# A change to a kernel

A Trainium2 kernel in raw Bass. Each change is traced through the code before it is run; then its result is given, and at the end why.

## The inputs

From the reference program:

~~~python
D_MODEL = 1024
BATCH = 1
SEQ = 256
DEPTH = 1
D_RNN = 1024
RNN_BLOCKS = 8
RNN_BLOCK_W = D_RNN // RNN_BLOCKS
CONV_W = 4
LRU_C = 8.0
N_HEADS = 8
HEAD_DIM = 128
D_ATTN = N_HEADS * HEAD_DIM
ROT_DIM = HEAD_DIM // 4
ROPE_THETA = 500000.0
DILATED_GROUPS = ((128, 1), (512, 4), (2048, 16))
NEG_INF = -1e30
IN_WIDTHS = (D_RNN, D_RNN, D_ATTN, D_ATTN, D_ATTN, D_ATTN, D_MODEL, D_MODEL)
D_IN = sum(IN_WIDTHS)
IN_SPLITS = [int(s) for s in np.cumsum(IN_WIDTHS)[:-1]]
NORM_EPS = 1e-6
DEPTH_2 = 2
PLE_DIM = 256
D_FF = 2816
EPS = 1e-6
ROPE_THETA_2 = 10000.0
RET_THETA = 10000.0
N_NORMS = 7
A_HEADS = 4
A_DK = 128
A_DV = 128
A_CHUNK = 64
B_Q_HEADS = 8
B_KV_HEADS = 2
B_HEAD_DIM = 64
B_WINDOW = 128
B_BLOCK = 128
C_HEADS = 4
C_DK = 256
C_DV = 512
C_CHUNK = 128
N_EVEN = (DEPTH_2 + 1) // 2
N_ODD = DEPTH_2 // 2
A_KW = A_HEADS * A_DK
A_VW = A_HEADS * A_DV
B_QW = B_Q_HEADS * B_HEAD_DIM
B_KW = B_KV_HEADS * B_HEAD_DIM
EVEN_IN = 2 * A_KW + 2 * A_VW + B_QW + 2 * B_KW
def setup_inputs(seed=0):
    out = dict(first_inputs(seed))
    for name, value in second_inputs(seed + 1).items():
        if name != "x":
            out[name + "_2"] = value
    return out
def setup_inputs(seed=0):
    import zlib
    import numpy as np
    out = dict(_drawn_inputs(seed))
    spreads = {}
    factors = {'g_norm': 8.0,
     'b_mod': 4.484,
     'b_gate': 27.388,
     'conv_b': 7.419,
     'b_a': 63.762,
     'b_x': 50.495,
     'hgrn_lb_2': 6.031}
    for name, (base, spread) in spreads.items():
        noise = np.random.default_rng([zlib.crc32(name.encode()), seed]).standard_normal(out[name].shape)
        drawn = base * np.exp(spread * noise) if base else spread * noise
        out[name] = __import__('jax').numpy.asarray(drawn.astype(out[name].dtype))
    for name, factor in factors.items():
        out[name] = (out[name] * factor).astype(out[name].dtype)
    return out
~~~

## The kernel

This version passes the check below. Parts that the changes do not touch are left out, as marked.

~~~python
import math
from contextlib import ExitStack
import numpy as np
import concourse.bass as bass
from concourse import mybir
from concourse.alu_op_type import AluOpType as ALU
F32 = mybir.dt.float32
F32R = mybir.dt.float32r
I32 = mybir.dt.int32
ACT = mybir.ActivationFunctionType
AX_X = mybir.AxisListType.X
P = 128
SEQ, D = 256, 1024
TOK = SEQ // P
KC = D // P
UNIT = 2048
RING = 4
BANK = 512
EPS = 1e-6
NEG = -1e30
HEADS, HD = 8, 128
ROT1 = HD // 4
CONV_W = 4
# ... lines 24 to 30 stand in the diff
B_HEADS, B_HD, B_KV = 8, 64, 2
C_HEADS, C_DK, C_DV = 4, 256, 512
FREQ1, FREQB, FREQC = ROT1 // 2, B_HD // 2, C_DK // 2
FREQS = FREQ1 + FREQB + FREQC
ROPE1 = slice(0, FREQ1)
ROPEB = slice(FREQ1, FREQ1 + FREQB)
ROPEC = slice(FREQ1 + FREQB, FREQS)
# ... lines 38 to 75 left out
def build(nc, io):
    with ExitStack() as ctx:
        def sem(name):
            return ctx.enter_context(nc.semaphore(name))
        base = [(nc.sbuf_usable_end - nc.sbuf_bytes_remaining + 31) // 32 * 32]
        def placed(name, shape, dtype, at):
            return nc.alloc_sbuf_tensor_at(name, shape, dtype, offset=at)
        def sb(name, shape, dtype=F32):
            at = base[0]
            base[0] += (4 * int(np.prod(shape[1:])) + 31) // 32 * 32
            assert base[0] <= nc.sbuf_usable_end, (name, base[0], nc.sbuf_usable_end)
            return placed(name, shape, dtype, at)
        raw = sb("raw", [P, RING, UNIT])
        whi = sb("whi", [P, RING, UNIT], F32R)
        wlo = sb("wlo", [P, RING, UNIT], F32R)
# ... lines 91 to 98 stand in the diff
        bgate = placed("bgate", [P, 2 * D], F32, g_at)
        sin_t = sb("sin_t", [P, TOK, FREQS])
        cos_t = sb("cos_t", [P, TOK, FREQS])
        c_act = sb("c_act", [P, KC])
        mod = sb("mod", [P, 16])
        scale_g = sb("scale_g", [P, KC])
        sp8 = sb("sp8", [P, KC])
        nsp8 = sb("nsp8", [P, KC])
# ... lines 107 to 113 left out
        pre_rs = sb("pre_rs", [P, TOK])
        ss = sb("ss", [P, 4])
# ... lines 116 to 184 left out
              placed("pp1", [P, TOK, D], F32, pp1_at)]
        hid_hi = sb("hid_hi", [P, FF_CHUNKS, SEQ], F32R)
        hid_lo = sb("hid_lo", [P, FF_CHUNKS, SEQ], F32R)
# ... lines 188 to 193 stand in the diff
        kk = sb("kk", [P, A_HEADS, SEQ])
        qsT = sb("qsT", [P, A_HEADS, SEQ])
        rope_at = base[0]
# ... lines 197 to 233 left out
        acc = [ctx.enter_context(nc.psum_tensor(f"acc{t}", [P, 2 * BANK], F32)) for t in range(TOK)]
        turn = ctx.enter_context(nc.psum_tensor("turn", [P, 2, BANK], F32))
        aux = ctx.enter_context(nc.psum_tensor("aux", [P, 2, BANK], F32))
# ... lines 237 to 246 left out
        unit_used = sem("unit_used")
# ... lines 248 to 256 left out
        first_sums = sem("first_sums")
        mix_ready = sem("mix_ready")
        acc_free = [sem(f"acc_free{t}") for t in range(TOK)]
        turned = [sem(f"turned{i}") for i in range(2)]
        moved = [sem(f"moved{i}") for i in range(2)]
        fed_hi = sem("fed_hi")
        staged_act, staged_dve = sem("staged_act"), sem("staged_dve")
        ss_ready, rstd_ready = sem("ss_ready"), sem("rstd_ready")
        pre_sums, pre_rstd = sem("pre_sums"), sem("pre_rstd")
        half_sums, embed_half = sem("half_sums"), sem("embed_half")
        normed = sem("normed")
# ... lines 268 to 285 left out
        silu_done = sem("silu_done")
# ... lines 287 to 291 left out
        sink_in, sink_exp = sem("sink_in"), sem("sink_exp")
        even_consts, swa_scored, swa_max, swa_p = sem("even_consts"), sem("swa_scored"), sem("swa_max"), sem("swa_p")
# ... lines 294 to 299 stand in the diff
            return slice(P * t, P * t + P)
        def wait_rest(engine, u, it=None):
            engine.wait_ge(lo_ready, u + 1 if it is None else it * RING + (u + 1))
        def mod_source(half, r):
            pair, part = r // 2, slice(D * (r % 2), D * (r % 2) + D)
# ... lines 305 to 309 left out
        def mod_count(half, r):
            return half * len(MOD_DVE[0]) + MOD_DVE[half].index(r) + 1
# ... lines 312 to 324 stand in the diff
                    n["u"] += 1
                    if u >= U_TOTAL:
                        return
                    more = 0 if it is None else it
                    act.wait_ge(loaded[u % RING], more * 16 + 16 * (loads_of(u) // RING + 1))
                    if u < RING:
                        act.wait_ge(mod_columns, min(u + 1, 2))
                        act.wait_ge(mod_used, mod_count(0, 2 * u + 1))
                    else:
                        act.wait_ge(unit_used, more * RING + (u - RING + 1))
                    act.activation(whi[:, u % RING, :], raw[:, u % RING, :], ACT.Copy).then_inc(hi_ready, 1)
            def sums(t, units=RING, it=None):
                n["e"][t] += 1
                if t == 0:
                    n["first"] += 1
                    act.wait_ge(first_sums, n["first"] if it is None else it + n["first"])
                else:
                    n["used"] += units
                    act.wait_ge(unit_used, n["used"] if it is None else it * RING + n["used"])
            def mix():
                n["mix"] += 1
                act.wait_ge(mix_ready, n["mix"])
            def square_sum(src, junk):
                i = n["ss"] % 4
                n["ss"] += 1
                act.activation(junk, src, ACT.Square, accum_out=ss[:, i:i + 1]).then_inc(ss_ready, 1)
            def pre_square(t, junk):
                act.activation(junk, h[:, t, :], ACT.Square, accum_out=pre_ss[:, t:t + 1]).then_inc(pre_sums, 1)
            def pre_scale(t):
                n["pre"] += 1
                act.wait_ge(pre_rstd, n["pre"])
            def next_turn(it=None):
                b, k = n["tb"] % 2, n["tb"] // 2
                n["tb"] += 1
                act.wait_ge(turned[b], (0 if it is None else it) + (k + 1))
                return b
# ... lines 361 to 403 left out
            def block1_sums(g, t):
# ... lines 405 to 417 left out
                elif g in (G_GR, G_GA):
                    sums(t)
                    act.wait_ge(acc_free[t], n["e"][t])
                    dst = sgr if g == G_GR else sga
# ... lines 422 to 432 left out
            def block1_turned(g, t):
                if g in (G_Q, G_K):
                    n["tb"] += 1
                    b = next_turn()
                    dst = qT if g == G_Q else kT
                    act.activation(dst[:, 4:8, lanes(t)], turn[:, b, :].rearrange("p (c s) -> p c s", c=4),
                                   ACT.Copy).then_inc(moved[b], 1)
                elif g in (G_XZ0, G_XZ1):
# ... lines 441 to 446 left out
                    if t == TOK - 1:
# ... lines 448 to 450 left out
                        for c in range(4):
                            f = 4 * half + c
                            act.activation(xc[:, c, :], xr[:, c, CONV_W - 1:], ACT.Identity,
                                           bias=cols[:, COL["conv_b"] + f:COL["conv_b"] + f + 1],
                                           scale=cols[:, COL["conv_w"] + 8 * (CONV_W - 1) + f:
# ... lines 456 to 458 left out
            def gates(half, which):
# ... lines 460 to 470 left out
                if which == 1:
# ... lines 472 to 475 left out
                    for c in range(4):
                        act.activation(xr[:, c, CONV_W - 1:], rg[:, c, :], ACT.Tanh,
                                       scale=sp8[:, 4 * half + c:4 * half + c + 1]).then_inc(tanh_done, 1)
            def decays(half):
                act.wait_ge(tanh_done, 4 * half + 4)
                for c in range(4):
                    act.activation(rg[:, c, :], rg[:, c, :], ACT.Exp,
                                   scale=nsp8[:, 4 * half + c:4 * half + c + 1]).then_inc(
# ... lines 484 to 495 left out
            for s in range(SLOTS + 1):
# ... lines 497 to 515 left out
                if s == TABLES_SLOT:
                    for table, ready in ((sin_t, 1), (cos_t, 2)):
                        act.wait_ge(angles_ready, ready)
# ... lines 519 to 537 left out
                if s == GATEB_SLOT + 2:
                    act.wait_ge(rnn_out, 2)
                    act.wait_ge(gateb_ready, 1)
                    act.activation(gate_b[:, :].rearrange("p (b n) -> p b n", b=2), aux[:, :, :], ACT.Copy)\
                        .then_inc(gateb_moved, 1)
            def embed(layer):
                act.wait_ge(ple_loaded, 16 * (layer + 1))
                act.activation(pT_hi[layer][:, :, :], pT[layer][:, :, :], ACT.Copy).then_inc(ple_hi, 1)
            def ffn(second, layer):
                def silu(t, it=None):
# ... lines 548 to 559 stand in the diff
                    act.dma_start(bias_b[:, :], io["bias_b"]).then_inc(even_loaded, 16)
                    act.dma_start(mask_a[:, :], io["mask_a"]).then_inc(even_loaded, 16)
                    act.dma_start(reset_a[:, :], io["reset_a"].partition_broadcast(P)).then_inc(even_loaded, 16)
# ... lines 563 to 568 left out
                feed(feed_hi, 1)
# ... lines 570 to 578 left out
                load_gains(gpost, io["norm_g"][layer, 5:6, :] if second else io["norm_g"][layer, 1:2, :],
                           post_loaded)
                if not second:
                    load_gains(gpre, io["norm_g"][layer, 2:3, :], pre_loaded)
                elif layer == 0:
                    load_gains(gpre, io["norm_g"][1, 0:1, :], pre_loaded)
                if not late:
                    for t in range(TOK):
# ... lines 587 to 622 stand in the diff
                    if t == 0:
                        hi()
                        feed(feed_hi, 0)
                    if not second:
                        after_h()
                        pre_square(t, sgl[:, :, :, :].rearrange("p t i n -> p (t i n)"))
                    if t == 0:
                        hi(3)
            def embedding(layer):
                junk = hid[:, :, :, :].rearrange("p t i n -> p (t i n)")
                halves = [slice(0, BANK), slice(BANK, D)]
                def gate_half(half):
                    act.activation(xn[:, 1, halves[half]], acc[1][:, halves[half]], ACT.Sigmoid).then_inc(ple_gate, 1)
                def square_half(half):
                    n["ple"] += 1
                    act.wait_ge(ple_mul, n["ple"])
# ... lines 639 to 645 left out
                act.activation(xn[:, 0, :], acc[0][:, :], ACT.Sigmoid).then_inc(ple_gate, 1)
                n["ple"] += 1
                act.wait_ge(ple_mul, n["ple"])
# ... lines 649 to 680 left out
            def even():
# ... lines 682 to 684 left out
                turns0 = n["tb"] + 2
# ... lines 686 to 695 left out
                def evacuate_swa(t):
                    pre_scale(t)
                    sums(t, units=3)
                    act.activation(vb[:, t, :], acc[t][:, BANK + P:BANK + 2 * P], ACT.Identity,
                                   scale=pre_rs[:, t:t + 1]).then_inc(v_ready, 1)
                    act.activation(xn[:, t, 0:BANK + P], acc[t][:, 0:BANK + P], ACT.Identity,
                                   scale=pre_rs[:, t:t + 1]).then_inc(acc_free[t], 1)
                def forget_query(t):
                    sums(t)
                    act.activation(xn[:, t, 0:BANK], acc[t][:, 0:BANK], ACT.Identity,
                                   scale=pre_rs[:, t:t + 1]).then_inc(staged_act, 1)
                    act.activation(xn[:, t, BANK:D], acc[t][:, BANK:D], ACT.Identity,
                                   scale=pre_rs[:, t:t + 1]).then_inc(acc_free[t], 1)
# ... lines 709 to 714 left out
                def probs(k):
                    act.wait_ge(swa_max, k + 1)
                    for j in range(2):
                        i, s = k + 4 * j, 2 * (k % 2) + j
                        act.activation(s2[:, s, 0:P], aux[:, j, 0:P], ACT.Exp, bias=nm[:, i, 0:1],
                                       scale=B_HD ** -0.5, accum_out=den[:, i, 0:1])
                        last = act.activation(s2[:, s, P:], aux[:, j, P:3 * P], ACT.Exp, bias=nm[:, i, 1:2],
                                              scale=B_HD ** -0.5, accum_out=den[:, i, 1:2])
# ... lines 723 to 731 left out
                def fed(name, chunk, t):
# ... lines 733 to 921 left out
        def _(pool):
# ... lines 923 to 967 left out
            for layer in range(2):
                norms()
                if layer == 0:
                    pool.wait_ge(even_loaded, 16 * 5)
                    for t in range(TOK):
                        pool.wait_ge(silu_ready, t + 1)
                        pool.tensor_tensor(sga2[:, t, :, :], sga2[:, t, :, :],
                                           onorm_a[:, :].rearrange("p (o d) -> p o d", o=1)
                                           .to_broadcast([P, A_HEADS, P]), ALU.mult).then_inc(gated, 1)
                    for t in range(TOK):
                        rstd_heads(t, A_HEADS, P)
                else:
                    pool.wait_ge(odd_loaded, 16 * 2)
                    for pair in range(2):
                        for t in range(TOK):
                            pool.wait_ge(acc_free[t], gates_at[TOK * pair + t])
                            part = sgc[:, t, 2 * pair:2 * pair + 2, :]
                            pool.tensor_tensor(part, part, onorm_c[:, :].rearrange("p (o d) -> p o d", o=1)
                                               .to_broadcast([P, 2, C_DV]), ALU.mult).then_inc(gated, 1)
# ... lines 987 to 989 left out
                norms(pre=False)
# ... lines 991 to 994 left out
                if layer == 0:
                    rstd_pre(1)
# ... lines 997 to 1003 stand in the diff
            def settle():
                dve.wait_ge(dve_step, n["step"])
            def lo(times=1, it=None):
                for _ in range(times):
                    u = n["u"]
                    n["u"] += 1
                    if u >= U_TOTAL:
                        return
                    dve.wait_ge(hi_ready, u + 1 if it is None else it * RING + (u + 1))
                    dve.tensor_tensor(wlo[:, u % RING, :], raw[:, u % RING, :],
                                      whi[:, u % RING, :].bitcast(F32), ALU.subtract).then_inc(lo_ready, 1)
            def sums(t, units=RING, it=None):
                n["e"][t] += 1
                if t == 0:
                    n["first"] += 1
                    dve.wait_ge(first_sums, n["first"] if it is None else it + n["first"])
                else:
                    n["used"] += units
                    dve.wait_ge(unit_used, n["used"] if it is None else it * RING + n["used"])
            def no_sums(t, units=RING):
                n["e"][t] += 1
                n["first" if t == 0 else "used"] += 1 if t == 0 else units
            def next_turn(it=None):
                b, k = n["tb"] % 2, n["tb"] // 2
                n["tb"] += 1
                dve.wait_ge(turned[b], k + 1 if it is None else it + (k + 1))
                return b
            def take(dst, b=None, columns=4 * P, groups=4):
                b = next_turn()
                src = turn[:, b, 0:columns]
                dve.tensor_copy(dst, src.rearrange("p (c s) -> p c s", c=groups) if groups > 1 else src)\
                    .then_inc(moved[b], 1)
                return b, (n["tb"] - 1) // 2 + 1
# ... lines 1037 to 1050 left out
            def pre(t, half):
# ... lines 1052 to 1063 left out
            def add_out(t, out, next_norm):
                r = next_rstd()
                for half in range(2):
                    ins = dve.scalar_tensor_tensor(h[:, t, halves[half]], out[:, halves[half]], r, h[:, t, halves[half]],
# ... lines 1068 to 1098 left out
            def mod_products(half, rows):
                dst, kinds = mod_part[:, D * half:D * half + D], ((0, BANK), (BANK, D))
# ... lines 1101 to 1113 left out
            def mod_begun(half):
# ... lines 1115 to 1117 left out
                for i in range(len(MOD_PE[half])):
                    at = 2 * KC * half + KC * i
                    ins = dve.tensor_tensor(by_kind(mod[:, :], half),
# ... lines 1121 to 1300 left out
            def conv(half, tap):
                dve.wait_ge(conv_begun, 4 * half + 4)
                for c in range(4):
                    f = COL["conv_w"] + 8 * tap + 4 * half + c
                    ins = dve.scalar_tensor_tensor(xc[:, c, :], xr[:, c, tap:tap + SEQ], cols[:, f:f + 1],
# ... lines 1306 to 1378 left out
            for s in range(SLOTS + 1):
# ... lines 1380 to 1425 left out
                if s in MOD2_UNITS:
# ... lines 1427 to 1429 left out
                    for c in range(2):
                        ins = dve.scalar_tensor_tensor(gate_part[:, :], raw[:, r, D * c:D * c + D],
                                                       c_act[:, 2 * r + c:2 * r + c + 1], gate_part[:, :],
                                                       ALU.mult, ALU.add)
# ... lines 1434 to 1439 left out
            def embed(layer):
                dve.wait_ge(ple_hi, layer + 1)
# ... lines 1442 to 1463 stand in the diff
                elif not second:
# ... lines 1465 to 1497 stand in the diff
                    add_out(t, xn[:, t, :], not second)
                    if t == 0:
                        feed(feed_lo, feed_hi, 0)
                        lo(RING)
            embed_rs = []
            def embedded_rows():
                mark(dve.tensor_tensor(pp[0][:, 1, :], pp[0][:, 1, :], gpost[:, :], ALU.mult))
                settle()
                dve.scalar_tensor_tensor(h[:, 1, :], pp[0][:, 1, :], embed_rs[0], h[:, 1, :], ALU.mult, ALU.add)\
                    .then_inc(h_ready, 1)
                n["h"] += 1
            def embedding(layer):
                gained = sgl[:, :, :, :].rearrange("p t i n -> p (t i n)")
                def embed(t, part):
                    n["ple"] += 1
                    dve.wait_ge(ple_gate, n["ple"])
# ... lines 1514 to 1516 left out
                def gains():
                    dve.wait_ge(pre_loaded, 16 * (n["pre"] + 1))
                    mark(dve.tensor_tensor(gained, h[:, 1, :], gpre[:, :], ALU.mult))
                    dve.wait_ge(post_loaded, 16 * (n["post"] + 1))
                    mark(dve.tensor_tensor(gains2[:, :], gpost[:, :], gpre[:, :], ALU.mult))
                def next_rows():
                    dve.wait_ge(ple_mul, n["ple"])
# ... lines 1524 to 1531 left out
                def scaled(t, part, last):
                    dve.wait_ge(ple_mul, n["ple"])
                    ins = dve.tensor_tensor(pp[layer][:, t, part], xn[:, t, part], gpost[:, part], ALU.mult)
# ... lines 1535 to 1568 left out
            def mixer_end(units):
                for t in range(TOK):
                    sums(t, units)
                    scale_out(t, acc[t][:, :], xn[:, t, :])
                    add_out(t, xn[:, t, :], True)
                    if t == 0:
                        feed(feed_lo, feed_hi, 0)
                        lo(RING)
            def even():
                mark(dve.memset(att_a[:, :, :], 0.0))
                dve.wait_ge(even_loaded, 16 * 5)
                mark(dve.tensor_scalar(nsink[:, :], sink_b[:, :], -1.0, None, ALU.mult))
# ... lines 1581 to 1587 stand in the diff
                    dve.wait_ge(turned[use % 2], use // 2 + 1)
                    return use % 2
                def turned_in(name, dst, columns=4 * P):
                    b = arrived(name)
                    src = turn[:, b, 0:columns]
                    dve.tensor_copy(dst, src.rearrange("p (c s) -> p c s", c=4) if columns > P else src)\
                        .then_inc(moved[b], 1)
                def fed(name, chunk, t):
                    b = arrived(name)
                    n["fed"] += 1
                    dve.wait_ge(fed_hi, n["fed"])
                    part = (slice(None), slice(chunk, chunk + 4), lanes(t))
                    dve.tensor_tensor(feed_lo[part], turn[:, b, :].rearrange("p (c s) -> p c s", c=4),
                                      feed_hi[part].bitcast(F32), ALU.subtract).then_inc(moved[b], 1)
# ... lines 1602 to 1723 left out
                for t in range(TOK):
                    dve.wait_ge(rstdm_ready, t + 1)
                    for a in range(A_HEADS):
                        ins = dve.scalar_tensor_tensor(ymix[:, t, P * a:P * a + P], aux[:, t, P * a:P * a + P],
# ... lines 1728 to 1747 left out
            def odd():
# ... lines 1749 to 1758 left out
                def gate_out(k):
# ... lines 1760 to 1762 left out
                    for e in range(2):
                        y = sgc[:, t, 2 * pair + e, :]
                        ins = dve.scalar_tensor_tensor(y, aux[:, e, :], rsm[:, k, e:e + 1], y, ALU.mult, ALU.mult)
# ... lines 1766 to 1769 left out
                for s in range(8 * ODD_O1 + 2):
# ... lines 1771 to 1793 left out
                    if s in ODD_TURNS and j != 4:
                        take((qcT if s < 15 else kcT)[:, 0:4, lanes(ODD_TURNS[s])])
                        n["tb"] += 1
# ... lines 1797 to 1802 left out
            odd()
            ffn(True, 1)
# ... lines 1805 to 1811 stand in the diff
                n["e"][t] += 1
            def three(out, xh, xl, wh, wl, first, last):
                pe.matmul(out, xh, wh, start=first, stop=False)
                pe.matmul(out, xh, wl, start=False, stop=False)
                return pe.matmul(out, xl, wh, start=False, stop=last)
            def wide(u, i, t):
# ... lines 1818 to 1840 left out
            def unit(u, t, it=None):
                if t == 0:
                    wait_rest(pe, u, it)
            def ends(ins, t, last):
                if t == 1:
                    ins.then_inc(unit_used, 1)
                elif last:
                    ins.then_inc(first_sums, 1)
            def turns(parts, it=None):
                b, k = n["tb"] % 2, n["tb"] // 2
                n["tb"] += 1
                if k:
                    pe.wait_ge(moved[b], k if it is None else it + k)
                for i, part in enumerate(parts):
                    last = pe.transpose(turn[:, b, P * i:P * i + P], part, ident[:, :])
                last.then_inc(turned[b], 1)
            def all_moved(it=None):
                for use in (n["tb"] - 1, n["tb"] - 2):
                    pe.wait_ge(moved[use % 2], use // 2 + 1 if it is None else it + (use // 2 + 1))
# ... lines 1860 to 1865 left out
            def feed_normed(rows):
                for half in (rows[:, 0:BANK], rows[:, BANK:D]):
                    n["normed"] += 1
                    pe.wait_ge(normed, n["normed"])
                    turns(chunks(half))
            def hooked(count, i, t):
                return i == (count - 2 if count == RING and t == 1 else count - 1)
            def group_wide(kinds, hooks, it=None):
                u0 = n["u"]
                n["u"] += len(kinds)
                for t in range(TOK):
                    ready(t, it)
                    for i, kind in enumerate(kinds):
                        if hooked(len(kinds), i, t):
                            hooks[t]()
                        unit(u0 + i, t, it)
                        ins = wide(u0 + i, i, t) if kind == "wide" else narrow(u0 + i, t)
                        ends(ins, t, i == len(kinds) - 1)
                    if t == 0 and len(kinds) and hooks[2] is not None:
                        hooks[2]()
            def group_deep(count, xh, xl, chunk, first, last, hooks):
                u0 = n["u"]
                n["u"] += count
                for t in range(TOK):
                    if first:
                        ready(t)
                    for i in range(count):
                        if hooked(count, i, t) and hooks[t] is not None:
                            hooks[t]()
                        unit(u0 + i, t)
                        ins = deep(u0 + i, i, t, xh, xl, chunk + 2 * i, first and i == 0, last and i == count - 1)
                        ends(ins, t, last and i == count - 1)
                    if t == 0 and hooks[2] is not None:
                        hooks[2]()
            def mod_column(half, i):
                r = MOD_PE[half][i]
                pe.wait_ge(mod_loaded[4 * half + r // 2], 16)
                for f in range(KC):
                    at = 2 * KC * half + KC * i + f
# ... lines 1905 to 1907 left out
            def mod_sums(half):
                pe.wait_ge(shift_part, half + 1)
                for f in range(KC):
                    if f == KC // 2:
                        pe.wait_ge(mod_used, mod_count(half, KC - 1))
                    at = KC * half + f
# ... lines 1914 to 2013 left out
            for s in range(4, SLOTS):
# ... lines 2015 to 2044 left out
                if i == 0:
                    ready(t)
                    if g == G_OR:
                        pe.wait_ge(rnn_fed, t + 1)
                    elif g > G_GA:
                        all_moved()
                u = RING * g + i
                unit(u, t)
                ins = wide(u, i, t) if g <= G_GA else deep(u, i, t, feed_hi, feed_lo, 2 * i, i == 0, i == 3)
# ... lines 2054 to 2075 stand in the diff
                all_moved()
                u0 = n["u"]
                n["u"] += RING
                for t in range(TOK):
                    ready(t)
# ... lines 2081 to 2090 left out
                if layer:
                    for half in range(2):
                        for i in range(RING):
# ... lines 2094 to 2099 left out
                            if half:
                                ins.then_inc(unit_used, 1)
# ... lines 2102 to 2105 left out
            def even():
                u0 = n["u"]
                n["u"] += U_EVEN
                turns0 = n["tb"] + 2
# ... lines 2110 to 2128 left out
                def swa_scores(k):
# ... lines 2130 to 2137 left out
                    for cols, q, keys in ((slice(0, P), slice(0, P), slice(0, P)),
                                          (slice(P, 3 * P), slice(P, 2 * P), slice(0, 2 * P))):
                        for j in range(2):
                            at = slice(B_HD * j, B_HD * j + B_HD)
# ... lines 2142 to 2355 left out
    count = ((c - s >= 0) & (c - s <= 128)).astype(np.int64)
# ... lines 2357 to 2381 left out
    half = [slice(0, BANK), slice(BANK, D)]
    first = [x_r[:, half[0]], z_r[:, half[0]], q, k, v, z_a]
    second = [x_r[:, half[1]], z_r[:, half[1]], g_r, g_a]
# ... lines 2385 to 2388 left out
    units = [mods, opening] + [wide_units(w) for w in first[2:]]
# ... lines 2390 to 2398 left out
    for layer in range(2):
# ... lines 2400 to 2409 left out
    units = np.concatenate(units)
# ... lines 2411 to 2414 left out
    columns = np.concatenate(
        [by_feature(y) for y in (a["c"][0], a["g_norm"][0], a["b_mod"][0, 0:2 * D], a["conv_w"][0], a["conv_b"][0],
                                 a["b_a"][0], a["b_x"][0], a["lam"][0], a["hgrn_lb_2"])], axis=1)
# ... lines 2418 to 2440 left out
~~~

## The check

Each version is built for the chip and then run in the instruction-level simulator with its race detector on. The run must end, and the outputs must be finite and agree with the reference within bounds. A version can fail by a data race, a semaphore race, a deadlock, NaN or inf, wrong values, a read of memory that it has not written, or a refusal by the build. The simulator fills memory that was never written with NaN and refuses most reads of bytes that still belong to an earlier tile. The race detector takes semaphore waits and drains, with what follows from them, as order. Queue order serves between TensorE's matmuls and transposes, except in the row-tile case below; on another engine it does not order a compute instruction's write after an earlier compute instruction's read, whatever the distance. It also counts as data races, when nothing orders them, two engines on one PSUM bank and 32-partition quadrant, reads included; two matmuls from different row tiles of one tiling mode into one bank and quadrant; and two Pool instructions in which different Q7 cores both read or both write the same 16 partitions, the cores being counted from each operand's start partition. A wait on an engine's compute instruction covers its earlier compute instructions. Most reads of SBUF or PSUM bytes last written under another tensor's name are refused, padding included.

## Change 1, to the kernel above

~~~diff
--- before.py
+++ after.py
@@ -24,7 +24,8 @@
 LRU_C = 8.0
 FF = 2816
 FF_TILES = FF // 256
-FF_GROUPS = FF_TILES // 2
+FF_FIRST, FF_LAST = 2, FF_TILES - 1
+FF_LOOPS = (FF_LAST - FF_FIRST) // 2 - 1
 FF_CHUNKS = FF // P
 PLE = 256
 A_HEADS, A_CHUNK = 4, 64
@@ -91,8 +92,8 @@
         mod_raw = placed("mod_raw", [P, N_MOD1, UNIT], F32, base[0] - 8 * RING * UNIT)
         h = sb("h", [P, TOK, D])
         xn = sb("xn", [P, TOK, D])
-        feed_hi = sb("feed_hi", [P, KC, SEQ], F32R)
-        feed_lo = sb("feed_lo", [P, KC, SEQ], F32R)
+        feeds = sb("feeds", [P, 2, KC, SEQ], F32R)
+        feed_hi, feed_lo = feeds[:, 0, :, :], feeds[:, 1, :, :]
         g_at = base[0]
         gpre = sb("gpre", [P, D])
         gpost = sb("gpost", [P, D])
@@ -188,6 +189,7 @@
         sgl = sb("sgl", [P, TOK, 2, 256])
         hid = sb("hid", [P, TOK, 2, 256])
         gains2 = sb("gains2", [P, D])
+        rs_row = sb("rs_row", [P, SEQ])
         assert base[0] <= pp1_at
         base[0] = pool_at
         base[0] = pool_at + 4 * TOK * D
@@ -294,6 +296,7 @@
         swa_mixed, pt_ready, q_silu, hgrn_out = sem("swa_mixed"), sem("pt_ready"), sem("q_silu"), sem("hgrn_out")
         sq_ready, sqm_ready, rstdm_ready, silu_ready, gated = (
             sem("sq_ready"), sem("sqm_ready"), sem("rstdm_ready"), sem("silu_ready"), sem("gated"))
+        gate_scaled, hid_made, hid_split = sem("gate_scaled"), sem("hid_made"), sem("hid_split")
         ple_gate, ple_mul, ple_hi, ple_lo = sem("ple_gate"), sem("ple_mul"), sem("ple_hi"), sem("ple_lo")
         ple_done, ple_out = sem("ple_done"), sem("ple_out")
         def lanes(t):
@@ -312,13 +315,16 @@
         MODS_USED = len(MOD_DVE[0]) + len(MOD_DVE[1])
         def wait_gate_used(engine, r):
             engine.wait_ge(mod_used, MODS_USED + r + 1)
+        def by_two(ap):
+            return ap.rearrange("p (i n) -> p i n", i=2)
         def chunks(ap, n=4):
             return [ap[:, P * i:P * i + P] for i in range(n)]
         gates_at = []
         block = ctx.enter_context(nc.Block())
         @block.scalar
         def _(act):
-            n = {"u": 0, "e": [0, 0], "first": 0, "used": 0, "tb": 0, "ss": 0, "h": 0, "ple": 0, "mix": 0, "pre": 0}
+            n = {"u": 0, "e": [0, 0], "first": 0, "used": 0, "tb": 0, "ss": 0, "h": 0, "ple": 0, "mix": 0, "pre": 0,
+                 "scaled": 0, "made": 0}
             def hi(times=1, it=None):
                 for _ in range(times):
                     u = n["u"]
@@ -548,12 +554,27 @@
                     sums(t, it=it)
                     act.activation(sgl[:, t, :, :], acc[t][:, :].rearrange("p (i n) -> p i n", i=2)[:, :, 0:256],
                                    ACT.Silu, scale=pre_rs[:, t:t + 1]).then_inc(silu_done, 1)
-                def hidden(g, t, count=4, it=None):
-                    b = next_turn(it)
-                    dst = hid_hi[:, 4 * g:4 * g + count, lanes(t)] if it is None else \
-                        hid_hi[:, bass.ds(it * 4 + 4 * g, 4), lanes(t)]
-                    act.activation(dst, turn[:, b, 0:P * count].rearrange("p (c s) -> p c s", c=count),
+                def hidden(t):
+                    b = next_turn()
+                    act.activation(hid_hi[:, 0:4, lanes(t)], turn[:, b, :].rearrange("p (c s) -> p c s", c=4),
                                    ACT.Copy).then_inc(fed_hi, 1)
+                def tile_gate(it=None):
+                    n["scaled"] += 1
+                    act.wait_ge(gate_scaled, n["scaled"] if it is None else it * 2 + n["scaled"])
+                    act.activation(sgl[:, :, 0, :], sgl[:, :, 0, :], ACT.Silu).then_inc(silu_done, 1)
+                    n["e"] = [k + 1 for k in n["e"]]
+                    n["first"] += 1
+                    n["used"] += 2
+                def tile_hi(j, it=None):
+                    n["made"] += 1
+                    act.wait_ge(hid_made, n["made"] if it is None else it * 2 + n["made"])
+                    at = slice(2 * j, 2 * j + 2) if it is None else bass.ds(it * 4 + 2 * j, 2)
+                    act.activation(hid_hi[:, at, :], hid[:, :, 0, :], ACT.Copy).then_inc(fed_hi, 1)
+                def tile_done(j, it=None):
+                    hi(1, it)
+                    tile_gate(it)
+                    hi(1, it)
+                    tile_hi(j, it)
                 if second:
                     pass
                 elif layer == 0:
@@ -587,36 +608,28 @@
                         pre_scale(t)
                     silu(0)
                 hi(3)
-                hidden(0, 0)
+                n["tb"] += 1
+                hidden(0)
                 hi()
                 if late:
                     pre_scale(1)
                 silu(1)
-                loops = FF_GROUPS - 1
+                hidden(1)
+                tile_done(FF_FIRST)
                 start = {k: list(v) if k == "e" else v for k, v in n.items()}
-                with act.Fori(0, FF_GROUPS - 1) as it:
-                    hidden(0, 1, it=it)
-                    silu(0, it)
-                    hi(3, it)
-                    hidden(1, 0, it=it)
-                    hi(1, it)
-                    silu(1, it)
-                n.update(u=start["u"] + RING * loops, used=start["used"] + RING * loops,
-                         first=start["first"] + loops, tb=start["tb"] + 2 * loops,
-                         e=[k + loops for k in start["e"]])
-                sums(0)
-                act.activation(sgl[:, 0, 0, :], acc[0][:, 0:256], ACT.Silu, scale=pre_rs[:, 0:1]).then_inc(silu_done, 1)
-                hi()
-                sums(1, units=2)
-                act.activation(sgl[:, 1, 0, :], acc[1][:, 0:256], ACT.Silu, scale=pre_rs[:, 1:2]).then_inc(silu_done, 1)
-                hidden(FF_GROUPS - 1, 1)
+                with act.Fori(0, FF_LOOPS) as it:
+                    for j in (FF_FIRST + 1, FF_FIRST + 2):
+                        tile_done(j, it)
+                n.update(u=start["u"] + RING * FF_LOOPS, used=start["used"] + RING * FF_LOOPS,
+                         first=start["first"] + 2 * FF_LOOPS, scaled=start["scaled"] + 2 * FF_LOOPS,
+                         made=start["made"] + 2 * FF_LOOPS, e=[k + 2 * FF_LOOPS for k in start["e"]])
+                tile_done(FF_LAST - 1)
+                tile_done(FF_LAST)
                 hi(3)
-                hidden(FF_GROUPS, 0, 2)
-                hi()
-                hidden(FF_GROUPS, 1, 2)
                 if not second and layer == 0:
                     embed(0)
-                hi(2 * RING - 4)
+                hi()
+                hi(3)
                 for t in range(TOK):
                     sums(t, units=U_FFN_OUT)
                     square_sum(acc[t][:, :], xn[:, t, :])
@@ -997,7 +1010,8 @@
         @block.vector
         def _(dve):
             n = {"u": 0, "e": [0, 0], "first": 0, "used": 0, "tb": 0, "fed": 0, "rs": 0, "step": 0, "silu": 0,
-                 "h": 0, "ple": 0, "post": 0, "pre": 0, "aux": 0, "att": 0}
+                 "h": 0, "ple": 0, "post": 0, "pre": 0, "aux": 0, "att": 0,
+                 "made": 0}
             def mark(ins):
                 n["step"] += 1
                 ins.then_inc(dve_step, 1)
@@ -1442,22 +1456,51 @@
                 dve.tensor_tensor(pT_lo[layer][:, :, :], pT[layer][:, :, :], pT_hi[layer][:, :, :].bitcast(F32), ALU.subtract)\
                     .then_inc(ple_lo, 1)
             def ffn(second, layer):
-                def mul(t, it=None, tiles=2, units=RING):
-                    no_sums(t, units)
+                def mul(t):
+                    no_sums(t)
+                    n["silu"] += 1
+                    dve.wait_ge(silu_done, n["silu"])
+                    up = by_two(acc[t][:, :])[:, :, 256:512]
+                    dve.scalar_tensor_tensor(hid[:, t, :, :], up, pre_rs[:, t:t + 1], sgl[:, t, :, :],
+                                             ALU.mult, ALU.mult)\
+                        .then_inc(acc_free[t], 1)
+                def hidden(t):
+                    b = next_turn()
+                    n["fed"] += 1
+                    dve.wait_ge(fed_hi, n["fed"])
+                    dve.tensor_tensor(hid_lo[:, 0:4, lanes(t)], turn[:, b, :].rearrange("p (c s) -> p c s", c=4),
+                                      hid_hi[:, 0:4, lanes(t)].bitcast(F32), ALU.subtract).then_inc(moved[b], 1)
+                def tile_sum(c, it=None):
+                    sums(c, 2, it)
+                    both = acc[c][:, :].rearrange("p (i x n) -> p i x n", i=2, x=2)
+                    dve.tensor_tensor(sgl[:, c, :, :], both[:, :, 0, :], both[:, :, 1, :], ALU.add).then_inc(acc_free[c], 1)
+                def tile_scale(it=None):
+                    for c in range(2):
+                        dve.wait_ge(acc_free[c], n["e"][c] if it is None else it * 2 + n["e"][c])
+                    rows = sgl[:, :, :, :].rearrange("p t i n -> p (t i) n")
+                    dve.tensor_tensor(rows, rows, rs_row[:, :].rearrange("p (o n) -> p o n", o=1)
+                                      .to_broadcast([P, 4, SEQ]), ALU.mult).then_inc(gate_scaled, 1)
+                def tile_product(it=None):
                     n["silu"] += 1
                     dve.wait_ge(silu_done, n["silu"] if it is None else it * 2 + n["silu"])
-                    up = acc[t][:, :].rearrange("p (i n) -> p i n", i=2)[:, 0:tiles, 256:512]
-                    dve.scalar_tensor_tensor(hid[:, t, 0:tiles, :], up, pre_rs[:, t:t + 1], sgl[:, t, 0:tiles, :],
-                                             ALU.mult, ALU.mult)\
-                        .then_inc(acc_free[t], 1)
-                def hidden(g, t, count=4, it=None):
-                    b = next_turn(it)
+                    dve.tensor_tensor(hid[:, :, 0, :], sgl[:, :, 0, :], sgl[:, :, 1, :], ALU.mult).then_inc(hid_made, 1)
+                    n["made"] += 1
+                    dve.wait_ge(hid_made, n["made"] if it is None else it * 2 + n["made"])
+                def tile_lo(j, it=None):
                     n["fed"] += 1
                     dve.wait_ge(fed_hi, n["fed"] if it is None else it * 2 + n["fed"])
-                    at = slice(4 * g, 4 * g + count) if it is None else bass.ds(it * 4 + 4 * g, 4)
-                    dve.tensor_tensor(hid_lo[:, at, lanes(t)],
-                                      turn[:, b, 0:P * count].rearrange("p (c s) -> p c s", c=count),
-                                      hid_hi[:, at, lanes(t)].bitcast(F32), ALU.subtract).then_inc(moved[b], 1)
+                    at = slice(2 * j, 2 * j + 2) if it is None else bass.ds(it * 4 + 2 * j, 2)
+                    dve.tensor_tensor(hid_lo[:, at, :], hid[:, :, 0, :], hid_hi[:, at, :].bitcast(F32), ALU.subtract)\
+                        .then_inc(hid_split, 1)
+                def tile_done(j, it=None):
+                    tile_sum(1, it)
+                    tile_scale(it)
+                    lo(1, it)
+                    tile_product(it)
+                    if j < FF_LAST:
+                        tile_sum(0, it)
+                    tile_lo(j, it)
+                    lo(1, it)
                 feed(feed_lo, feed_hi, 1)
                 if not second and layer == 0:
                     block1_h(1, block1_rs[0])
@@ -1465,33 +1508,29 @@
                     embedded_rows()
                 mul(0)
                 lo(3)
-                hidden(0, 0)
+                row_moved = take(rs_row[:, :], columns=SEQ, groups=1)
+                hidden(0)
                 lo()
                 mul(1)
-                loops = FF_GROUPS - 1
+                hidden(1)
+                dve.wait_ge(moved[row_moved[0]], row_moved[1])
+                tile_sum(0)
+                tile_done(FF_FIRST)
                 start = {k: list(v) if k == "e" else v for k, v in n.items()}
-                with dve.Fori(0, loops) as it:
-                    hidden(0, 1, it=it)
-                    mul(0, it)
-                    lo(3, it)
-                    hidden(1, 0, it=it)
-                    lo(1, it)
-                    mul(1, it)
-                n.update(u=start["u"] + RING * loops, used=start["used"] + RING * loops,
-                         first=start["first"] + loops, tb=start["tb"] + 2 * loops, fed=start["fed"] + 2 * loops,
-                         silu=start["silu"] + 2 * loops, e=[k + loops for k in start["e"]])
-                mul(0, tiles=1)
-                lo()
-                mul(1, tiles=1, units=2)
-                hidden(FF_GROUPS - 1, 1)
-                lo()
-                lo(2)
-                hidden(FF_GROUPS, 0, 2)
-                lo()
-                hidden(FF_GROUPS, 1, 2)
+                with dve.Fori(0, FF_LOOPS) as it:
+                    for j in (FF_FIRST + 1, FF_FIRST + 2):
+                        tile_done(j, it)
+                n.update(u=start["u"] + RING * FF_LOOPS, used=start["used"] + RING * FF_LOOPS,
+                         first=start["first"] + 2 * FF_LOOPS, fed=start["fed"] + 2 * FF_LOOPS,
+                         silu=start["silu"] + 2 * FF_LOOPS, e=[k + 2 * FF_LOOPS for k in start["e"]],
+                         made=start["made"] + 2 * FF_LOOPS)
+                tile_done(FF_LAST - 1)
+                tile_done(FF_LAST)
+                lo(3)
                 if not second and layer == 0:
                     embed(0)
-                lo(2 * RING - 4)
+                lo()
+                lo(3)
                 for t in range(TOK):
                     sums(t, U_FFN_OUT)
                     scale_out(t, acc[t][:, :], xn[:, t, :], 0.5)
@@ -1581,7 +1620,6 @@
                 feed(feed_lo, feed_hi, 1)
                 settle()
                 turns0 = n["tb"]
-                assert turns0 % 2 == 0
                 n["tb"] += len(EVEN_TURNS)
                 def arrived(name):
                     use = turns0 + EVEN_TURNS.index(name)
@@ -1805,7 +1843,7 @@
             embedding(1)
         @block.tensor
         def _(pe):
-            n = {"u": 0, "e": [0, 0], "tb": 0, "h": 0, "dve": 0, "act": 0, "aux": 0, "normed": 0}
+            n = {"u": 0, "e": [0, 0], "tb": 0, "h": 0, "dve": 0, "act": 0, "aux": 0, "normed": 0, "split": 0}
             def ready(t, it=None):
                 if n["e"][t]:
                     pe.wait_ge(acc_free[t], n["e"][t] if it is None else it + n["e"][t])
@@ -2054,22 +2092,52 @@
                 ends(ins, t, i == 3)
             n["u"] = RING * (G_WO + 1)
             def ffn(second, layer):
-                def hidden(g, t, count=4, it=None, back=0):
-                    pe.wait_ge(acc_free[t], n["e"][t] - back if it is None else it + n["e"][t])
-                    turns([hid[:, t, c // 2, P * (c % 2):P * (c % 2) + P] for c in range(count)], it)
+                def hidden(t):
+                    pe.wait_ge(acc_free[t], n["e"][t])
+                    turns([hid[:, t, c // 2, P * (c % 2):P * (c % 2) + P] for c in range(4)])
+                def rows_scale():
+                    pe.wait_ge(pre_rstd, TOK * ((1, 3), (4, 6))[layer][1 if second else 0])
+                    turns([pre_rs[:, t:t + 1].to_broadcast([P, P]) for t in range(TOK)])
+                def turned_unit(u, half, c):
+                    s = u % RING
+                    for b in range(2):
+                        both = acc[c][:, BANK * b:BANK * b + BANK]
+                        for k in range(4):
+                            kc, at = 4 * half + k, BANK * k + SEQ * b + P * c
+                            w = slice(at, at + P)
+                            pe.matmul(both, whi[:, s, w], feeds[:, :, kc, :], start=kc == 0, stop=False)
+                            ins = pe.matmul(both[:, 0:SEQ], wlo[:, s, w], feed_hi[:, kc, :], start=False, stop=kc == KC - 1)
+                    return ins
+                def tile(it=None, hook=None):
+                    u0 = n["u"]
+                    n["u"] += 2
+                    for c in range(2):
+                        ready(c, None if it is None else it * 2)
+                        for half in range(2):
+                            if half and not c and hook is not None:
+                                hook()
+                            unit(u0 + half, c, it)
+                            ends(turned_unit(u0 + half, half, c), c, half == 1)
                 all_moved()
-                group_wide(["wide"] * 4, [lambda: feed_normed(xn[:, 1, :]), lambda: hidden(0, 0),
-                                          all_moved])
-                loops = FF_GROUPS - 1
+                def second_hook():
+                    rows_scale()
+                    hidden(0)
+                group_wide(["wide"] * 4, [lambda: feed_normed(xn[:, 1, :]), second_hook, all_moved])
+                tile(hook=lambda: hidden(1))
+                tile()
                 start = {k: list(v) if k == "e" else v for k, v in n.items()}
-                with pe.Fori(0, loops) as it:
-                    group_wide(["wide"] * 4, [lambda: hidden(0, 1, it=it), lambda: hidden(1, 0, it=it), None], it)
-                n.update(u=start["u"] + RING * loops, tb=start["tb"] + 2 * loops, e=[k + loops for k in start["e"]])
-                group_wide(["wide"] * 2, [lambda: None, lambda: hidden(FF_GROUPS - 1, 1, back=1), None])
-                hooks = [lambda: hidden(FF_GROUPS, 0, 2, back=1), lambda: hidden(FF_GROUPS, 1, 2, back=1), None]
-                group_deep(3, hid_hi, hid_lo, 0, True, False, hooks)
+                with pe.Fori(0, FF_LOOPS) as it:
+                    for _ in range(2):
+                        tile(it)
+                n.update(u=start["u"] + RING * FF_LOOPS, e=[k + 2 * FF_LOOPS for k in start["e"]])
+                tile()
+                all_moved()
+                split0 = n["split"]
+                n["split"] += FF_TILES - FF_FIRST
+                pe.wait_ge(hid_split, split0 + 7 - FF_FIRST)
+                group_deep(3, hid_hi, hid_lo, 0, True, False, [None, None, None])
                 group_deep(4, hid_hi, hid_lo, 6, False, False, [None, None, None])
-                all_moved()
+                pe.wait_ge(hid_split, n["split"])
                 rows = h if second else xn
                 group_deep(4, hid_hi, hid_lo, 14, False, True, [None, lambda: feed_normed(rows[:, 0, :]), None])
             def embedding(layer):
~~~

### Trace

1. The hunks, in order.
 - Constants: `FF_GROUPS` goes; `FF_FIRST=2`, `FF_LAST=10`, `FF_LOOPS=(10-2)//2-1=3`.
 - SBUF: `feed_hi` and `feed_lo` become views of one `feeds`; `rs_row` [P,256] F32 is added.
 - Semaphores `gate_scaled`, `hid_made`, `hid_split`; helper `by_two`; two ScalarE counters.
 - ScalarE `ffn`: `hidden` for tiles 0 and 1 only, then `tile_gate`, `tile_hi`, `tile_done`, with a `Fori` of 3 trips over two tiles.
 - VectorE counter `made`; `ffn` gets `tile_sum`, `tile_scale`, `tile_product`, `tile_lo`, `tile_done`.
 - `even`: the assert on `turns0 % 2` goes.
 - TensorE: counter `split`; `rows_scale`, `turned_unit`, `tile`, new waits before the down product.

2. Do the tile counts agree? ScalarE and VectorE run tile 2, loop tiles 3 to 8, then 9 and 10: nine. TensorE runs 2 and 3, loop tiles 4 to 9, then 10: nine. ScalarE `hi` calls number 3+1+18+3+1+3=29; the old ones were 3+1+16+1+3+1+4=29. VectorE `lo` gives the same 29. These close.

3. Is the orientation of `turned_unit` right? The stationary operand is [128 k, 128 features] at `BANK*k + SEQ*b + P*c`, and the moving operand is `feeds[:, :, kc, :]` with 2*256=512 columns, one bank. The result is features by (hi tokens, lo tokens), with gate in bank b=0 and up in b=1. The old last tile used two "wide" units for one 512-column tile, so a unit holding 4 k-chunks by 512 columns fits `kc = 4*half + k`. The body of `wide` and the packing are left out. `start=kc == 0` comes once per bank, and `wlo` adds into columns 0:256, whose bits are set. No fault shows there.

4. Row scale: the transpose of `pre_rs[:, t:t+1].to_broadcast([P, P])` puts token scales along the free dimension on every partition. `take` writes 256 columns of `rs_row`, and `dve.wait_ge(moved[row_moved[0]], row_moved[1])` precedes the reads. The wait values 2, 6, 8, 12 match two increments per norm. Who else uses the overlaid bytes of `rs_row` is left out.

5. Turns: each engine counts two for the feed, one for the row scale and two for `hidden`; ScalarE skips the row scale by `n["tb"] += 1`. The closing feed makes 7, so parity changes. `arrived` uses `use % 2` and `use // 2 + 1`, valid for either parity. Other users inside `even` are partly left out.

6. Can the start deadlock? The second hook runs before unit 2 at t=1 and needs `pre_rstd` and `mul(0)`. `mul(0)` needs `silu(0)`, which comes before `hi(3)`. `hidden(1)` runs in tile 2 before its second half and needs `mul(1)`, which needs only the four wide units already issued. VectorE meets `take`, `hidden(0)`, `lo()`, `mul(1)`, `hidden(1)` in that order, and nothing there waits on the rest of tile 2. It closes.

7. Semaphores in the loop. Per tile TensorE posts `first_sums` once (c=0, last half), `unit_used` twice (c=1) and, through VectorE, each `acc_free[c]` once. A trip has two tiles, so `first_sums` rises by 2 and `unit_used` by 4. TensorE `ready(c, it * 2)` scales `acc_free` by 2. `gate_scaled`, `hid_made`, `silu_done` and `fed_hi` are scaled by 2. What does `tile_sum` use? It calls `sums(c, 2, it)`, and the unchanged VectorE helper has `dve.wait_ge(first_sums, n["first"] if it is None else it + n["first"])`. The multiplier is 1, right for the old loop with one `first_sums` per trip. The other arm, `it * RING + n["used"]`, gives 4 and is right.

8. Numbers. Let F be the `first_sums` value that completes tile 3's c=0 sum; VectorE enters the loop with `n["first"]`=F.
 - Trip 0: the call in `tile_done(3)` reads tile 4, needs F+1, waits F+1. The next reads tile 5, needs F+2, waits F+2. Right.
 - Trip 1: tile 6 needs F+3, waits 1+F+1=F+2. Tile 7 needs F+4, waits F+3.
 - Trip 2: tile 8 needs F+5, waits F+3. Tile 9 needs F+6, waits F+4.
 After the loop `first=start["first"] + 2 * FF_LOOPS` is right again, but the trips have run.

9. Could another wait order tile 6's c=0 matmuls before that read? The VectorE sequence before it, in `tile_done(5)`, is as follows. `tile_sum(1)` waits for `unit_used` of tile 5, issued before tile 6. `tile_scale` waits on its own `acc_free`. `lo(1)` waits `hi_ready`; the ring runs four units ahead, so in tile 2 that unit is u0+8 and needs only unit u0+4, tile 2's own, and likewise in tile 5 only tile 5's. `tile_product` waits `silu_done`, for which ScalarE waits `gate_scaled`, posted by VectorE. None of these depends on tile 6's sums.

10. Is TensorE free to be writing then? For tile 6 `ready(0, ...)` asks for `acc_free[0]` of tile 5, posted by the earlier `tile_sum(0)`. So `pe.matmul(both, ...)` writes acc[0] with nothing ordering VectorE's read of acc[0] after it. Same banks, same quadrants, two engines: an unordered access pair, and in the Trainium skill's PSUM page also a bank collision. The read also posts `acc_free[0]` too early, which can let tile 7's writes start before tile 6 is properly read.

11. `tile_sum` also feeds `dve.tensor_tensor` with `both[:, :, 0, :]` and `both[:, :, 1, :]`, both in PSUM. The Trainium skill's PSUM page says a VectorE instruction may take at most one tensor input from PSUM, and that the second reads as zeros with no error. That would drop the product with the low feed part. Whether the build refuses it is not stated; if it does, that comes before any run.

12. Reuse of `sgl` and `hid`: `tile_product` waits `hid_made` before the next `tile_sum(0)` overwrites `sgl`. `tile_lo` waits `fed_hi`, so ScalarE has read `hid` before the next product. `tile_scale` waits both `acc_free` values, sound if VectorE's `e` counter is exact; its earlier upkeep is partly left out.

13. Down product: `hid_split >= split0+5` covers tiles 2 to 6, chunks 4 to 13, and the first seven deep units read chunks 0 to 13. The later wait covers all nine tiles. `all_moved()` covers chunks 0 to 3. This closes.

14. Weighing: the `first_sums` wait is short by one on trip 1 and by two on trip 2 in every `ffn`, and no other chain orders the pair. The two-PSUM-input instruction is a second fault, whose treatment by the build is uncertain. The forecast is a data race on acc[0] between TensorE's tile 6 matmuls and VectorE's `tile_sum(0)`.

Verdict before the run: it fails with a data race (chance of passing: 4 in 100).

### Result

The version was refused by the build.

~~~text
AssertionError: tensor_tensor: in0 and in1 cannot both be in PSUM; an instruction reads at most one non-scalar input from PSUM (copy one to SBUF first)
  line 1010, in build: @block.vector
  line 1836, in _: ffn(False, 0)
  line 1517, in ffn: tile_sum(0)
  line 1476, in tile_sum: dve.tensor_tensor(sgl[:, c, :, :], both[:, :, 0, :], both[:, :, 1, :], ALU.add).then_inc(acc_free[c], 1)
~~~

## Trying a fix

Step 11 found this fault: `in0` and `in1` in the message are `both[:, :, 0, :]` and `both[:, :, 1, :]` of line 1476, reached from `tile_sum(0)` at line 1517. One half must pass through SBUF. Step 8's short `first_sums` wait is mended too.

~~~diff
--- before.py
+++ after.py
@@ -298,4 +298,5 @@
             sem("sq_ready"), sem("sqm_ready"), sem("rstdm_ready"), sem("silu_ready"), sem("gated"))
         gate_scaled, hid_made, hid_split = sem("gate_scaled"), sem("hid_made"), sem("hid_split")
+        half_copied = sem("half_copied")
         ple_gate, ple_mul, ple_hi, ple_lo = sem("ple_gate"), sem("ple_mul"), sem("ple_hi"), sem("ple_lo")
         ple_done, ple_out = sem("ple_done"), sem("ple_out")
@@ -1012,5 +1013,5 @@
             n = {"u": 0, "e": [0, 0], "first": 0, "used": 0, "tb": 0, "fed": 0, "rs": 0, "step": 0, "silu": 0,
                  "h": 0, "ple": 0, "post": 0, "pre": 0, "aux": 0, "att": 0,
-                 "made": 0}
+                 "made": 0, "copied": 0}
             def mark(ins):
                 n["step"] += 1
@@ -1031,5 +1032,5 @@
                 if t == 0:
                     n["first"] += 1
-                    dve.wait_ge(first_sums, n["first"] if it is None else it + n["first"])
+                    dve.wait_ge(first_sums, n["first"] if it is None else it * 2 + n["first"])
                 else:
                     n["used"] += units
@@ -1474,5 +1475,8 @@
                     sums(c, 2, it)
                     both = acc[c][:, :].rearrange("p (i x n) -> p i x n", i=2, x=2)
-                    dve.tensor_tensor(sgl[:, c, :, :], both[:, :, 0, :], both[:, :, 1, :], ALU.add).then_inc(acc_free[c], 1)
+                    dve.tensor_copy(sgl[:, c, :, :], both[:, :, 0, :]).then_inc(half_copied, 1)
+                    n["copied"] += 1
+                    dve.wait_ge(half_copied, n["copied"] if it is None else it * 4 + n["copied"])
+                    dve.tensor_tensor(sgl[:, c, :, :], sgl[:, c, :, :], both[:, :, 1, :], ALU.add).then_inc(acc_free[c], 1)
                 def tile_scale(it=None):
                     for c in range(2):
@@ -1524,5 +1528,5 @@
                          first=start["first"] + 2 * FF_LOOPS, fed=start["fed"] + 2 * FF_LOOPS,
                          silu=start["silu"] + 2 * FF_LOOPS, e=[k + 2 * FF_LOOPS for k in start["e"]],
-                         made=start["made"] + 2 * FF_LOOPS)
+                         made=start["made"] + 2 * FF_LOOPS, copied=start["copied"] + 4 * FF_LOOPS)
                 tile_done(FF_LAST - 1)
                 tile_done(FF_LAST)
~~~

The add now has one PSUM input, and the wait on `half_copied` orders its read of `sgl` after the copy. Each trip calls `tile_sum` four times, so `it * 4` fits; `first_sums` rises by two, so `it * 2` fits. `acc_free` still follows both reads. The risks are one more semaphore and the TensorE block, not yet built, above all `turned_unit` with its three-dimensional moving operand, and left-out users of the bytes of `rs_row`. A pass is likelier than not. Chance of passing: 66 in 100.

The patched version passed the check.

The run confirms that the build accepts the TensorE block and that the counts of `half_copied` and `first_sums` hold in the simulator; the patched version was not run on a chip. The patch cures the fault. It costs one more VectorE instruction and a wait per `tile_sum`, and `acc[c]` is freed only after both. The `it * 2` line closes steps 7 to 10, but no run tested it alone.

## Why change 1 failed

The `MATCH_VALUE_LOAD` pairs that the Trainium skill's PSUM page names aside, a VectorE instruction may take at most one tensor input from PSUM, the limit that step 11 takes from that page, and here the build applied it as the instruction was written. Before the change `mul` kept to it: its `up` came from `acc[t]`, while `sgl` lay in SBUF and `pre_rs` was a per-partition scalar. Splitting the sum into a high and a low half of one PSUM tensor removed that.

On a chip. The build refuses this version, so no program exists and nothing reaches a chip.

The trace in hindsight. Step 11 quoted the right operands and the right rule, then left open whether the build would refuse them. Step 14 treated that as uncertain and forecast the race instead. The check lists a refusal by the build as a way to fail, and operand placement is fixed where the instruction is written, so an illegal operand should have ranked above anything that needs a run. The first offending call also stands before the loop, while the race needs trip 1.

The race of steps 7 to 10 holds on recount, although no run shows it. The patched version does not have this fault, since its `sums` waits for `it * 2 + n["first"]`. The totals of step 2 (29 and 29) and the seven turns of step 5 also hold.

To carry over. When a change gives a VectorE instruction new inputs, find the memory of each one before tracing any semaphore: at most one of them, per-partition scalars and the inputs of the `MATCH_VALUE_LOAD` pairs on the PSUM page aside, may lie in PSUM. Here the build refused the first `tensor_tensor` with two, before any run could show a race.
